# Attention value path: storing V unsplit, splitting it after the transpose, merged probability-by-value matmuls, and a shifted unit schedule

A Trainium2 kernel in raw Bass, reviewed for correctness before it was run.

## The reference

~~~python
import math
import jax, jax.numpy as jnp
from jax import lax
import numpy as np
D_MODEL = 2048
BATCH = 1
SEQ = 1024
DEPTH = 1
CHUNK = 64
HEAD_DIM = 64
N_HEADS = 16
N_KV_HEADS = 2
GROUP = N_HEADS // N_KV_HEADS
ATTN_WIDTH = N_HEADS * HEAD_DIM
KV_WIDTH = N_KV_HEADS * HEAD_DIM
WINDOW = 128
WINDOW_CHUNKS = WINDOW // CHUNK
BAND = WINDOW_CHUNKS * CHUNK
N_BUCKETS = 32
MAX_DISTANCE = 128
CONV_WIDTH = D_MODEL // 2
CONV_K = 3
D_MIX = ATTN_WIDTH + CONV_WIDTH
SPLIT_SIZES = (ATTN_WIDTH, KV_WIDTH, KV_WIDTH, ATTN_WIDTH,
               CONV_WIDTH, CONV_WIDTH, CONV_WIDTH, CONV_WIDTH)
SPLIT_POINTS = tuple(int(s) for s in np.cumsum(SPLIT_SIZES)[:-1])
IN_COLS = int(sum(SPLIT_SIZES))
EPS = 1e-6
NEG = -1e30
kernel_name = "hymba_swa_sink_shortconv_t5bias"
def rmsnorm(x, w):
    xf = x.astype(jnp.float32)
    y = xf * lax.rsqrt(jnp.mean(xf * xf, axis=-1, keepdims=True) + EPS)
    return (y * w.astype(jnp.float32)).astype(x.dtype)
def t5_bucket(rel):
    n = -rel
    half = N_BUCKETS // 2
    ret = (n < 0).astype(np.int32) * half
    n = np.abs(n)
    max_exact = half // 2
    nf = np.maximum(n, 1).astype(np.float32)
    large = max_exact + (np.log(nf / max_exact) / math.log(MAX_DISTANCE / max_exact)
                         * (half - max_exact)).astype(np.int32)
    large = np.minimum(large, half - 1)
    return ret + np.where(n < max_exact, n, large).astype(np.int32)
def band_bias(rel_bias):
    i = np.arange(CHUNK)[:, None]
    j = np.arange(BAND)[None, :]
    rel = j - (WINDOW_CHUNKS - 1) * CHUNK - i
    bucket = jnp.asarray(t5_bucket(rel))
    b = jnp.take(rel_bias.astype(jnp.float32), bucket, axis=0)
    return jnp.transpose(b, (2, 0, 1)).reshape(N_KV_HEADS, GROUP, CHUNK, BAND)
def make_band(t):
    parts = []
    for s in reversed(range(WINDOW_CHUNKS)):
        if s == 0:
            parts.append(t)
        else:
            pad = [(0, 0)] * t.ndim
            pad[1] = (s, 0)
            parts.append(jnp.pad(t, pad)[:, :-s])
    return jnp.concatenate(parts, axis=2)
def swa_sink_attention(q, k, v, sinks, rel_bias):
    b_, s_, _ = q.shape
    nc = s_ // CHUNK
    q = q.reshape(b_, nc, CHUNK, N_KV_HEADS, GROUP, HEAD_DIM)
    kb = make_band(k.reshape(b_, nc, CHUNK, N_KV_HEADS, HEAD_DIM))
    vb = make_band(v.reshape(b_, nc, CHUNK, N_KV_HEADS, HEAD_DIM))
    logits = jnp.einsum('bnqkgd,bnskd->bnkgqs', q, kb).astype(jnp.float32)
    logits = logits * (1.0 / math.sqrt(HEAD_DIM)) + band_bias(rel_bias)[None, None]
    key_back = (WINDOW_CHUNKS - 1) - jnp.arange(BAND) // CHUNK
    valid = jnp.arange(nc)[:, None] >= key_back[None, :]
    logits = jnp.where(valid[None, :, None, None, None, :], logits, NEG)
    sink = sinks.astype(jnp.float32).reshape(1, 1, N_KV_HEADS, GROUP, 1, 1)
    m = jnp.maximum(jnp.max(logits, axis=-1, keepdims=True), sink)
    p = jnp.exp(logits - m)
    denom = jnp.sum(p, axis=-1, keepdims=True) + jnp.exp(sink - m)
    p = (p / denom).astype(vb.dtype)
    o = jnp.einsum('bnkgqs,bnskd->bnqkgd', p, vb)
    return o.reshape(b_, s_, ATTN_WIDTH)
def short_gated_conv(h, c_gate, b_gate, conv_w, conv_b):
    u = c_gate * h
    up = jnp.pad(u, ((0, 0), (CONV_K - 1, 0), (0, 0)))
    s_ = u.shape[1]
    y = conv_b
    for t in range(CONV_K):
        y = y + conv_w[t] * up[:, t:t + s_]
    return b_gate * y
def setup_inputs(seed: int = 0) -> dict:
    key = jax.random.key(seed)
    ks = jax.random.split(key, 9)
    f32 = jnp.float32
    x = jax.random.normal(ks[0], (BATCH, SEQ, D_MODEL), f32)
    norm_w = 1.0 + 0.02 * jax.random.normal(ks[1], (DEPTH, D_MODEL), f32)
    w_in = jax.random.normal(ks[2], (DEPTH, D_MODEL, IN_COLS), f32) * D_MODEL ** -0.5
    sinks = jax.random.normal(ks[3], (DEPTH, N_HEADS), f32)
    conv_w = jax.random.normal(ks[4], (DEPTH, CONV_K, CONV_WIDTH), f32) * CONV_K ** -0.5
    conv_b = 0.01 * jax.random.normal(ks[5], (DEPTH, CONV_WIDTH), f32)
    w_out = jax.random.normal(ks[6], (DEPTH, D_MIX, D_MODEL), f32) * D_MIX ** -0.5
    rel_bias = 0.5 * jax.random.normal(ks[7], (N_BUCKETS, N_HEADS), f32)
    final_norm_w = 1.0 + 0.02 * jax.random.normal(ks[8], (D_MODEL,), f32)
    return {"x": x, "norm_w": norm_w, "w_in": w_in, "sinks": sinks,
            "conv_w": conv_w, "conv_b": conv_b, "w_out": w_out,
            "rel_bias": rel_bias, "final_norm_w": final_norm_w}
def reference(x, norm_w, w_in, sinks, conv_w, conv_b, w_out, rel_bias, final_norm_w):
    for l in range(DEPTH):
        hn = rmsnorm(x, norm_w[l])
        proj = jnp.einsum('bsd,de->bse', hn, w_in[l])
        q, k, v, g_attn, h, c_gate, b_gate, g_conv = jnp.split(proj, SPLIT_POINTS, axis=-1)
        attn = swa_sink_attention(q, k, v, sinks[l], rel_bias)
        conv = short_gated_conv(h, c_gate, b_gate, conv_w[l], conv_b[l])
        mixed = jnp.concatenate([attn * jax.nn.silu(g_attn),
                                 conv * jax.nn.silu(g_conv)], axis=-1)
        x = x + jnp.einsum('bse,ed->bsd', mixed, w_out[l])
    return rmsnorm(x, final_norm_w)
_drawn_inputs = setup_inputs
def setup_inputs(seed=0):
    import zlib
    import numpy as np
    out = dict(_drawn_inputs(seed))
    spreads = {}
    factors = {'norm_w': 3.449, 'sinks': 64.0, 'conv_b': 61.587, 'final_norm_w': 8.186, 'rel_bias': 5.706}
    for name, (base, spread) in spreads.items():
        noise = np.random.default_rng([zlib.crc32(name.encode()), seed]).standard_normal(out[name].shape)
        drawn = base * np.exp(spread * noise) if base else spread * noise
        out[name] = __import__('jax').numpy.asarray(drawn.astype(out[name].dtype))
    for name, factor in factors.items():
        out[name] = (out[name] * factor).astype(out[name].dtype)
    return out
~~~

## The kernel before

This version passed the check below.

Parts that the change does not touch are left out, as marked.

~~~python
import math
from contextlib import ExitStack
import numpy as np
import concourse.bass as bass
from concourse import mybir
F32 = mybir.dt.float32
F32R = mybir.dt.float32r
ALU = mybir.AluOpType
ACT = mybir.ActivationFunctionType
AX_X = mybir.AxisListType.X
P = 128
D = 2048
S = 1024
CHUNK = 64
HEAD = 64
BAND = 2 * CHUNK
HEADS = 16
KVH = 2
PAIRS = HEADS // KVH // 2
ATTN = HEADS * HEAD
CONV = 1024
TAPS = 3
BUCKETS = 32
MAX_DISTANCE = 128
EPS = 1e-6
NEG = -1e30
SCALE = 1.0 / math.sqrt(HEAD)
REL = 192
LB = BAND + 1
N = 512
ST = S // P
KT = D // P
HK = KT // 2
QP = HK // 2
UNITS = S // CHUNK * KVH
GROUPS = CONV // P
K_ROW = ATTN
V_ROW = ATTN + KVH * HEAD
QKV_TILES = V_ROW // P + 1
GATE_COL = QKV_TILES * P
CONV_COL = GATE_COL + ATTN
GATES, QKV, CONV0, OUT0, OUT1 = 0, 1, 2, 6, 7
BLOCKS = 8
ORDER = [(2, 1, 3, 6, 7, 5, 4)] + [(2, 1, 6, 7, 5, 3, 4)] * 5 + [(1, 2, 3, 6, 7, 5, 4), (2, 1, 6, 7, 5, 3, 4)]
AT = [{p: i for i, p in enumerate(o)} for o in ORDER]
ON_CHIP = (GATES, OUT0)
W_HOME = {1: (0, 0), 2: (0, 1), 3: (0, 1), 6: (0, 0), 7: (0, 0), 5: (1, 0), 4: (1, 1)}
X_HOME = {1: (0, 0), 2: (0, 1), 3: (1, 1), 6: (1, 1), 7: (0, 0), 5: (1, 0), 4: (0, 1)}
WIDE = (4, 5, 4, 4, 4, 4, 4, 4)
LEN = 7 * QP
STEPS = BLOCKS * LEN
NW = 3
XH = 5
TAIL = 2
COPIED = [(o[0], 3, 7) if b in ON_CHIP else (o[0], 6, 7) for b, o in enumerate(ORDER)]
ADDED = [(o[1], 6, 5, 4) if b in ON_CHIP else (o[1], 5, 3, 4) for b, o in enumerate(ORDER)]
UNIT0 = CONV0 * LEN + 5
UNIT = 12
def at(b, p, q=0):
    return b * LEN + AT[b][p] * QP + q
def place(n):
    return n // LEN, ORDER[n // LEN][n % LEN // QP], n % QP
def copy_count(b, p, t):
# ... lines 64 to 68 left out
BANK, BANK_BEFORE = {}, {}
# ... lines 70 to 106 left out
X_PLACE, X_BEFORE, X_TURN, S_TURN = {}, {}, {}, {}
# ... lines 108 to 132 left out
XORD = [0, 1, 2, 3, 7, 4, 5, 6]
LATER = ([(t, g) for g in (0, 1) for t in range(4)]
         + [(t, g) for t in XORD[4:] for g in (2, 3)] + [(t, g) for t in XORD[4:] for g in (0, 1)])
TURNED = [(t, g) for t in range(4) for g in (2, 3)] + LATER
PLACED = [(t, g) for g in (2, 3) for t in range(4)] + LATER
TURNED_AT = {tg: i for i, tg in enumerate(TURNED)}
PLACED_AT = {tg: i for i, tg in enumerate(PLACED)}
ACT_PLACED = PLACED[-ST:]
TURN_BANK = {tg: i if i < 8 else 4 + i % 4 if i < 16 else 6 + i % 2 for i, tg in enumerate(PLACED)}
SQUARE_AT = {(1, 2): 7, (2, 1): 4, (2, 3): 5, (3, 2): 6}
VAR_AT = {(2, 0): 7, (2, 2): 4, (3, 0): 5, (3, 3): 6}
SCALE_HI_AT = {(2, 2): 7, (3, 2): 4, (4, 0): 5, (4, 2): 6}
SCALE_LO_AT = {(4, 1): 7, (4, 2): 4, (5, 1): 5, (5, 2): 6}
TURN_AT = {(3, 0): (7, 2), (4, 0): (4, 2), (4, 2): (5, 2), (5, 0): (6, 2),
           (5, 2): (7, 0), (6, 0): (4, 0), (6, 2): (5, 0), (7, 0): (6, 0)}
PLACE_AT = {(n, q + 1): tg for (n, q), tg in TURN_AT.items()}
# ... lines 149 to 161 left out
def build(nc, x, norm_w, w_in, sinks, conv_w, conv_b, w_out, rel_bias, final_norm_w, one_hot, out):
    ctx = ExitStack()
    with ctx:
        def sem(name):
            return ctx.enter_context(nc.semaphore(name))
        def sb(name, shape, offset, dt=F32):
            return nc.alloc_sbuf_tensor_at(name, shape, dt, offset=16512 + offset)[(slice(None),) * len(shape)]
        qkv_park = nc.dram_tensor("qkv_park", [2, QKV_TILES * P, CHUNK + S], F32, kind="Internal").ap()
        gate_park = nc.dram_tensor("gate_park", [ATTN, S], F32, kind="Internal").ap()
        mix_park = nc.dram_tensor("mix_park", [ATTN + CONV, S], F32, kind="Internal").ap()
        rel_park = nc.dram_tensor("rel_park", [HEADS, CHUNK, REL], F32, kind="Internal").ap()
        x_park = nc.dram_tensor("x_park", [2, LEN, P, 2, 2 * N], F32, kind="Internal").ap()
        y_park = nc.dram_tensor("y_park", [S, 2 * N], F32, kind="Internal").ap()
        KB = 1024
        raw = sb("raw", [P, 2, KT, N], 0)
        e = sb("e", [P, 4, 4, N], 64 * KB)
        Z = 96 * KB
        z = sb("z", [P, 2, KT, N], Z)
        w_ring = sb("w_ring", [P, NW, 2, 2, N], 160 * KB, F32R)
        X = 184 * KB
        x_main = sb("x_main", [P, XH, 2, N], X, F32R)
        x_far = [sb(f"x_far{i}", [P, 2, 2, N], Z + (48 + 8 * i) * KB, F32R) for i in range(2)]
        M = 204 * KB
# ... lines 185 to 195 left out
        x_raw = sb("x_raw", [P, 2, KT, P], Z)
        e_more = sb("e_more", [P, 4, N], Z + 16 * KB)
        stage = sb("stage", [P, 4, N], Z + 24 * KB)
        xw = sb("xw", [P, 2, 2, HK, P], Z + 32 * KB, F32R)
        stage_more = sb("stage_more", [P, N], X + 16 * KB)
        rel_rows = sb("rel_rows", [BUCKETS, HEADS], X + 18 * KB)
        hot_rows = sb("hot_rows", [BUCKETS, REL], X + 18 * KB + 64)
        rel_tab = sb("rel_tab", [HEADS, REL], X + 18 * KB + 832)
        zeros = sb("zeros", [P, CHUNK], X + 18 * KB + 1600)
        bias = sb("bias", [P, HEADS // 2, BAND], Z)
        logits = [sb(f"logits{i}", [P, PAIRS, LB], Z + 4096 + 2080 * i) for i in range(KVH)]
        probs = sb("probs", [P, PAIRS, LB], Z + 8256)
        v_win = sb("v_win", [P, 2, BAND], Z + 10336)
        g_cur = sb("g_cur", [P, PAIRS, CHUNK], Z + 11360)
        o_mix = sb("o_mix", [P, PAIRS, CHUNK], Z + 12384)
        o_lo = sb("o_lo", [P, PAIRS, CHUNK], Z + 13408)
        q_cur = sb("q_cur", [P, PAIRS * 2, CHUNK], Z + 14432, F32R)
        k_cur = sb("k_cur", [P, 2, BAND], Z + 16480, F32R)
        pt_hi = sb("pt_hi", [P, N], Z + 17504, F32R)
        pt_lo = sb("pt_lo", [P, N], Z + 19552, F32R)
        v_cur = sb("v_cur", [P, KVH, 3, HEAD], Z + 21600, F32R)
        u_buf = sb("u_buf", [P, 2, 2 + S], Z + 32 * KB - 32)
        y_buf = sb("y_buf", [P, 2, S], Z + 40 * KB)
        resid = [z[:, 0, 4 * i:4 * i + 4, :] for i in (0, 2, 3, 1)]
        y_back = [raw[:, 1, 0:HK, :].rearrange("p (t a) c -> p t (a c)", t=4),
                  z[:, 1, 0:HK, :].rearrange("p (t a) c -> p t (a c)", t=4)]
        final_row = raw[:, 0, 0:4, :].rearrange("p a c -> p (a c)")
# ... lines 223 to 229 left out
        row_inv = small[:, 36:40]
        y_ssq = small[:, 40:48]
        y_var = small[:, 48:56]
        y_rstd = small[:, 56:64]
        sink_row = small[:, 64:80]
        banks = ctx.enter_context(nc.psum_tensor("banks", [P, 8, N], F32))
        o_ps = banks[:, 5, :].rearrange("p (a j k) -> p a j k", a=2, j=PAIRS)
        logit_ps = banks[:, 6:8, :].rearrange("p b (j c k) -> p (b j) c k", j=PAIRS // 2, c=2)
        pt_ps = banks[:, 6, :]
        v_ps = banks[:, 7, :]
        constants_made = sem("constants_made")
        rows_loaded = sem("rows_loaded")
        rows_turned = sem("rows_turned")
# ... lines 243 to 298 left out
        inv_ready = sem("inv_ready")
        probs_ready = sem("probs_ready")
        probs_turned = sem("probs_turned")
        pt_hi_ready = sem("pt_hi_ready")
        pt_lo_ready = sem("pt_lo_ready")
        v_turned = sem("v_turned")
        v_ready = sem("v_ready")
        pv_done = sem("pv_done")
        o_lo_ready = sem("o_lo_ready")
        o_summed = sem("o_summed")
        o_ready = sem("o_ready")
        o_stored = sem("o_stored")
        conv_step = sem("conv_step")
# ... lines 312 to 363 left out
        def _(sp):
# ... lines 365 to 391 left out
            def load_x(n):
# ... lines 393 to 405 left out
                k = x_pair(n)
                to = x_main[:, 2 * k:2 * k + 2, :, :] if k < 2 else x_far[k - 2]
                sp.dma_start(to.rearrange("p i a c -> p (i a c)").bitcast(F32),
                             x_park[0 if made == GATES else 1, at(made, p, q) % LEN].rearrange("p i c -> p (i c)")
                             ).then_inc(x_loaded[k], 16)
            def store_gate(i, c, h):
                sp.wait_ge(gate_ready, 2 * i + 2)
                sp.dma_start(gate_v[:, 4 * c:4 * c + 4, h * N:(h + 1) * N], e[:, (0, 2, 3, 1)[2 * c + h], :, :]
                             ).then_inc(gate_stored[i], 16)
            def store_qkv(i, c, h):
                sp.wait_ge(qkv_lo_ready, 2 * i + 2)
                for part in range(2):
                    to = qkv_v[:, part, :, CHUNK + h * N:CHUNK + (h + 1) * N]
                    four, fifth = (stage[:, :, :], stage_more[:, :]) if part == 0 else (e[:, i, :, :], e_more[:, i, :])
                    sp.dma_start(to[:, 4 * c:4 * c + 4, :], four).then_inc(qkv_stored, 16)
                    sp.dma_start(to[:, K_ROW // P + c, :], fifth).then_inc(qkv_stored, 16)
            def load_rel():
                sp.wait_ge(step_done, LEN)
                sp.wait_ge(x_stored[0][4], S_TURN[LEN - 1, 1][1])
                sp.dma_start(rel_rows, rel_bias).then_inc(rel_loaded, 16)
                sp.dma_start(hot_rows, one_hot).then_inc(rel_loaded, 16)
                sp.dma_start(sink_row, bass.AP(tensor=sinks.tensor, offset=0, ap=[[0, P], [1, HEADS]])
                             ).then_inc(sinks_loaded, 16)
            def store_rel():
                sp.wait_ge(zeros_ready, 1)
                for c in range(2):
                    for m in (K_ROW // P, V_ROW // P):
                        sp.dma_start(qkv_v[:, c, m, 0:CHUNK], zeros).then_inc(pad_stored, 16)
                sp.wait_ge(rel_copied, 1)
                sp.dma_start(rel_park, rel_tab.unsqueeze(1).to_broadcast([HEADS, CHUNK, REL])).then_inc(rel_stored, 16)
            def load_bias():
                sp.wait_ge(rel_stored, 16)
                sp.wait_ge(pad_stored, 64)
                sp.wait_ge(qkv_stored, 16 * 16)
                sp.wait_ge(step_done, CONV0 * LEN)
                for par in range(2):
                    sp.dma_start(bias[par * CHUNK:(par + 1) * CHUNK, :, :],
                                 bass.AP(tensor=rel_park.tensor, offset=par * CHUNK * REL + CHUNK - 1,
                                         ap=[[REL - 1, CHUNK], [2 * CHUNK * REL, HEADS // 2], [1, BAND]])
                                 ).then_inc(bias_loaded, 16)
            def load_qk(u):
                if u > 0:
                    sp.wait_ge(qk_done, u)
                chunk, kv = u // 2, u % 2
                for c in range(2):
                    half = slice(c * HEAD, (c + 1) * HEAD)
                    sp.dma_start(q_cur[half, :, :].bitcast(F32),
                                 qkv_head[:, c, kv * PAIRS * 2:(kv + 1) * PAIRS * 2,
                                          (chunk + 1) * CHUNK:(chunk + 2) * CHUNK]).then_inc(qk_loaded, 16)
                    sp.dma_start(k_cur[half, :, :].bitcast(F32),
                                 qkv_head[:, :, K_ROW // HEAD + kv, chunk * CHUNK:chunk * CHUNK + BAND]
                                 ).then_inc(qk_loaded, 16)
            def load_v(chunk):
                if chunk > 0:
                    sp.wait_ge(v_turned, chunk)
                sp.dma_start(v_win, qkv_v[:, :, V_ROW // P, chunk * CHUNK:chunk * CHUNK + BAND]).then_inc(v_loaded, 16)
            def load_g(u):
                if u > 0:
                    sp.wait_ge(o_ready, u)
                sp.dma_start(g_cur, gate_v[:, (u % 2) * PAIRS:(u % 2 + 1) * PAIRS,
                                           u // 2 * CHUNK:(u // 2 + 1) * CHUNK]).then_inc(g_loaded, 16)
            def store_o(u):
                sp.wait_ge(o_ready, u + 1)
                sp.dma_start(mix_v[:, (u % 2) * PAIRS:(u % 2 + 1) * PAIRS, u // 2 * CHUNK:(u // 2 + 1) * CHUNK], o_mix
                             ).then_inc(o_stored, 16)
            def store_conv(b, h):
# ... lines 472 to 475 left out
            def load_mix(h, j):
                k = slice(2 * j, 2 * j + 2)
                sp.wait_ge(o_stored, 16 * UNITS)
                if j >= QP:
                    sp.wait_ge(conv_stored[h], 16 * (j - QP + 1))
# ... lines 481 to 536 left out
            for n in range(-3, STEPS):
# ... lines 538 to 542 left out
                i = AT[b][p]
                for quarter in range(4):
                    u, o = unit_at(n, quarter)
                    if o == 1:
                        if u + 1 < UNITS:
                            load_qk(u + 1)
                    elif o == 2:
                        if 0 < u <= UNITS:
                            store_o(u - 1)
                        if u < UNITS:
                            load_g(u)
                    elif o == 9 and u % 2 == 0 and u // 2 + 1 < UNITS // KVH:
                        load_v(u // 2 + 1)
                    if b == GATES:
# ... lines 557 to 645 left out
        def _(pool):
            pool.memset(ident[:, :], 0.0).then_inc(constants_made, 1)
            pool.memset(minus_half, -0.5).then_inc(constants_made, 1)
            pool.wait_ge(constants_made, 1)
# ... lines 650 to 665 left out
            def more_s2():
                pool.wait_ge(more_lo_ready, AT[QKV][1] + 1)
                pool.wait_ge(more_s_ready, 1)
                pool.tensor_tensor(a11, a21, a11, ALU.subtract).then_inc(more_s_ready, 1)
            def more_s4():
                pool.wait_ge(more_lo_ready, AT[QKV][2] + 1)
                pool.wait_ge(more_s_ready, 2)
                pool.tensor_tensor(a12, a12, a11, ALU.subtract).then_inc(more_s_ready, 1)
            def more_s3():
                pool.wait_ge(more_lo_ready, AT[QKV][6] + 1)
                pool.wait_ge(more_s_ready, 3)
                pool.tensor_tensor(a11, a22, a11, ALU.subtract).then_inc(more_s_ready, 1)
            def store_y(i, c, h):
                p = (ORDER[OUT0][1], 5, 5, 4)[i]
# ... lines 680 to 725 left out
        def _(act):
            def w_hi(n):
# ... lines 728 to 741 left out
                k = h * HK + 2 * q
                act.activation(w_ring[:, n % NW, :, 0, :], raw[:, c, k:k + 2, :], ACT.Copy).then_inc(w_hi_ready, 1)
            def x_hi(n, i):
                b, p, q = place(n)
# ... lines 746 to 761 left out
                for was, j in X_BEFORE[n, i]:
                    act.wait_ge(step_done, was + 1)
                    if was // LEN in ON_CHIP:
                        act.wait_ge(x_stored[was // LEN == OUT0][S_TURN[was, j][0]], S_TURN[was, j][1])
                act.activation(x_halves(n)[i][:, 0, :], z[:, h, kt16, :], ACT.Copy).then_inc(x_hi_ready, 1)
            def square_x(t):
                act.wait_ge(x_tile_loaded[(0, 1, 2, 3, 1, 2, 3, 4)[t]], 32 if 4 <= t < 7 else 16)
# ... lines 769 to 785 left out
            def copy_out(b, p, t):
                to = (0, 2, 3)[COPIED[b].index(p)]
                if t == 0:
                    if to == 0:
                        if b == GATES:
                            act.wait_ge(x_turned, TURNED_AT[0, 1] + 1)
                        elif b == QKV:
                            act.wait_ge(gate_ready, 8)
                            act.wait_ge(gate_stored[0], 16)
                        elif b == CONV0:
                            act.wait_ge(qkv_stored, 16 * 4)
                        elif b <= OUT0:
                            act.wait_ge(conv_step, conv_count(b - 1, 17))
                        else:
                            act.wait_ge(y_stored[0], 16)
                    elif to == 2:
                        if b == GATES:
                            act.wait_ge(x_turned, 4 * ST)
                        elif b == QKV:
                            act.wait_ge(gate_stored[2], 16)
                        elif b == CONV0:
                            act.wait_ge(qkv_stored, 16 * 12)
                        elif b <= OUT0:
                            act.wait_ge(conv_step, conv_count(b - 1, 20))
                        else:
                            act.wait_ge(y_stored[2], 16)
                    else:
                        if b == GATES:
                            act.wait_ge(x_turned, 4 * ST)
                        elif b == QKV:
                            act.wait_ge(gate_stored[3], 16)
                        elif b == CONV0:
                            act.wait_ge(qkv_stored, 16 * 16)
                        elif b <= OUT0:
                            act.wait_ge(conv_stored[0], 16 * (b - CONV0))
                        else:
                            act.wait_ge(y_stored[3], 16)
                if t < WIDE[b] - 1:
                    act.wait_ge(tile_done, tiles_done(b, p, t))
                else:
                    act.wait_ge(step_done, at(b, p, QP - 1) + 1)
                act.activation(e_tile(b, to, t), banks[:, BANK[b, p, t], :], ACT.Copy).then_inc(copy_ready, 1)
            def tanh_gate(i, half):
                to = (1, 0, 0, 0)[i]
# ... lines 830 to 837 left out
                pair = slice(2 * half, 2 * half + 2)
                act.activation(e[:, to, pair, :], e[:, i, pair, :], ACT.Tanh, scale=0.5).then_inc(gate_tanh, 1)
            def more_hi(p):
                i = AT[QKV][p]
# ... lines 842 to 852 left out
                if i >= 2:
                    act.wait_ge(step_done, at(QKV, ORDER[QKV][i - 2], QP - 1) + 1)
                act.activation(xw[:, i % 2, 0, :, :], x_raw[:, c, h * HK:(h + 1) * HK, :], ACT.Copy
                               ).then_inc(more_hi_ready, 1)
            def qkv_hi(i):
                act.wait_ge(sum_ready, sum_count(QKV, (ORDER[QKV][1], 5, 3, 4)[i], 4))
                if i == 0:
                    act.wait_ge(step_done, LEN)
                    act.wait_ge(x_stored[0][4], S_TURN[LEN - 1, 1][1])
                else:
                    act.wait_ge(qkv_stored, 16 * 4 * i)
                act.activation(stage[:, :, :].bitcast(F32R), e[:, i, :, :], ACT.Copy).then_inc(qkv_hi_ready, 1)
                act.activation(stage_more[:, :].bitcast(F32R), e_more[:, i, :], ACT.Copy).then_inc(qkv_hi_ready, 1)
            def exp_logits(u):
                act.wait_ge(min_ready, u + 1)
                if u > 0:
                    act.wait_ge(probs_turned, u)
                for j in range(PAIRS):
                    op = act.activation(probs[:, j, :], logits[u % 2][:, j, :], ACT.Exp, bias=row_min[:, j:j + 1],
                                        scale=-1.0, accum_out=row_sum[:, j:j + 1])
                op.then_inc(exp_done, 1)
            def turn_v(chunk):
                act.wait_ge(v_turned, chunk + 1)
                for i, c in enumerate((0, 1, 0)):
                    op = act.activation(v_cur[:, :, i, :], v_ps[:, c * P:(c + 1) * P].rearrange("p (h d) -> p h d", h=KVH),
                                        ACT.Copy)
                op.then_inc(v_ready, 1)
            def turn_p(u):
                act.wait_ge(probs_turned, u + 1)
                act.activation(pt_hi[:, :], pt_ps, ACT.Copy).then_inc(pt_hi_ready, 1)
            def move_o_lo(u):
                act.wait_ge(pv_done, u + 1)
                for par in range(2):
                    rows, other = (slice(i * HEAD, (i + 1) * HEAD) for i in (par, 1 - par))
                    op = act.activation(o_lo[rows, :, :], o_ps[other, par, :, :], ACT.Copy)
                op.then_inc(o_lo_ready, 1)
            def tanh_conv(b, h):
# ... lines 890 to 931 left out
            for n in range(STEPS):
                b, p, q = place(n)
                i = AT[b][p]
                for quarter in range(4):
                    if q == QP - 1 and quarter > 0 and p in COPIED[b]:
                        copy_out(b, p, quarter - 1)
                    if quarter == 0 and n > 0 and q == 0:
                        was_b, was_p, _ = place(n - 1)
                        if was_p in COPIED[was_b]:
                            for t in range(3, WIDE[was_b]):
                                copy_out(was_b, was_p, t)
                    u, o = unit_at(n, quarter)
                    if o == 0 and 0 < u <= UNITS:
                        move_o_lo(u - 1)
                    elif 0 <= u < UNITS:
                        if o == 3:
                            exp_logits(u)
                        elif o == 8:
                            if u % 2 == 0:
                                turn_v(u // 2)
                            turn_p(u)
                    if quarter == 0:
                        l = 2 * n + 3
                        if l < 2 * STEPS and l // (2 * LEN) in ON_CHIP:
# ... lines 956 to 1023 left out
        def _(dve):
            def w_lo(n):
# ... lines 1026 to 1029 left out
                dve.tensor_tensor(w_ring[:, n % NW, :, 1, :], raw[:, c, k:k + 2, :], w_ring[:, n % NW, :, 0, :],
                                  ALU.subtract).then_inc(w_lo_ready, 1)
            def x_lo(n, i):
                b, p, q = place(n)
# ... lines 1034 to 1053 left out
            def s2(b, q):
                k = slice(2 * q, 2 * q + 2)
                dve.wait_ge(w_lo_ready, at(b, 1, q) + 1)
                dve.wait_ge(s1_ready, QP * b + q + 1)
                dve.tensor_tensor(raw[:, 0, k, :], raw[:, 1, k, :], raw[:, 0, k, :], ALU.subtract).then_inc(s2_ready, 1)
            def s4(b, q):
                k, high = slice(2 * q, 2 * q + 2), slice(HK + 2 * q, HK + 2 * q + 2)
                dve.wait_ge(w_lo_ready, at(b, 2, q) + 1)
                dve.wait_ge(s2_ready, QP * b + q + 1)
                dve.tensor_tensor(raw[:, 0, high, :], raw[:, 0, high, :], raw[:, 0, k, :], ALU.subtract).then_inc(s4_ready, 1)
            def s3(b, q):
                k, high = slice(2 * q, 2 * q + 2), slice(HK + 2 * q, HK + 2 * q + 2)
                dve.wait_ge(w_lo_ready, at(b, 6, q) + 1)
                dve.wait_ge(s4_ready, QP * b + q + 1)
                dve.tensor_tensor(raw[:, 0, k, :], raw[:, 1, high, :], raw[:, 0, k, :], ALU.subtract).then_inc(s3_ready, 1)
            def t1(b, q):
                k = slice(2 * q, 2 * q + 2)
                if b == GATES:
                    dve.wait_ge(hn_act_ready, ACT_PLACED.index((6, q // 2)) + 1)
                else:
                    dve.wait_ge(mix_loaded[q], 16)
                    dve.wait_ge(mix_loaded[8 + q], 16)
                dve.tensor_tensor(z[:, 1, k, :], z[:, 1, k, :], z[:, 0, k, :], ALU.subtract).then_inc(t1_ready, 1)
            def t2(b, q):
                k, high = slice(2 * q, 2 * q + 2), slice(HK + 2 * q, HK + 2 * q + 2)
                dve.wait_ge(x_lo_ready, x_index(at(b, 3, q), 1) + 1)
                dve.wait_ge(t1_ready, (QP if b == OUT0 else 0) + q + 1)
                dve.tensor_tensor(z[:, 1, high, :], z[:, 1, high, :], z[:, 1, k, :], ALU.subtract).then_inc(t2_ready, 1)
            def t3(b, q):
                k, high = slice(2 * q, 2 * q + 2), slice(HK + 2 * q, HK + 2 * q + 2)
                dve.wait_ge(x_lo_ready, x_index(at(b, 1, q), 1) + 1)
                dve.wait_ge(t2_ready, (QP if b == OUT0 else 0) + q + 1)
                dve.tensor_tensor(z[:, 0, k, :], z[:, 1, high, :], z[:, 0, k, :], ALU.subtract).then_inc(t3_ready, 1)
            def t4(b, q):
                high = slice(HK + 2 * q, HK + 2 * q + 2)
                dve.wait_ge(x_lo_ready, x_index(at(b, 2, q), 1) + 1)
                dve.wait_ge(t2_ready, (QP if b == OUT0 else 0) + q + 1)
                dve.tensor_tensor(z[:, 0, high, :], z[:, 1, high, :], z[:, 0, high, :], ALU.subtract).then_inc(t4_ready, 1)
            def sums(b, p, t):
                if t == 0 and p == 5:
                    if b == QKV:
                        dve.wait_ge(gate_stored[1], 16)
                    elif b == CONV0:
                        dve.wait_ge(qkv_stored, 16 * 8)
                    elif CONV0 < b <= OUT0:
                        dve.wait_ge(conv_stored[1], 16 * (b - CONV0))
                    elif b == OUT1:
                        dve.wait_ge(y_stored[1], 16)
                if b == OUT1 and p == 4 and t == 3:
                    dve.wait_ge(step_done, STEPS - TAIL + 1)
# ... lines 1104 to 1128 left out
                else:
                    dve.wait_ge(sum_ready, sum_count(b, 5, t))
                    if b == OUT1:
                        dve.wait_ge(resid_added[3], 2)
                    dve.tensor_tensor(e3, e3, ps, ALU.subtract).then_inc(sum_ready, 1)
            def silu_gate(i, half):
                at_tanh = (1, 0, 0, 0)[i]
# ... lines 1136 to 1139 left out
            def more_lo(p):
                i = AT[QKV][p]
                c, h = W_HOME[p]
                dve.wait_ge(more_hi_ready, i + 1)
                dve.tensor_tensor(xw[:, i % 2, 1, :, :], x_raw[:, c, h * HK:(h + 1) * HK, :], xw[:, i % 2, 0, :, :],
                                  ALU.subtract).then_inc(more_lo_ready, 1)
            def qkv_lo(i):
                dve.wait_ge(qkv_hi_ready, 2 * i + 2)
                dve.tensor_tensor(e[:, i, :, :].bitcast(F32R), e[:, i, :, :], stage[:, :, :], ALU.subtract
                                  ).then_inc(qkv_lo_ready, 1)
                dve.tensor_tensor(e_more[:, i, :].bitcast(F32R), e_more[:, i, :], stage_more[:, :], ALU.subtract
                                  ).then_inc(qkv_lo_ready, 1)
            def relative_table():
                dve.wait_ge(step_done, LEN)
                dve.wait_ge(x_stored[0][4], S_TURN[LEN - 1, 1][1])
                dve.memset(zeros, 0.0).then_inc(zeros_ready, 1)
                dve.wait_ge(rel_turned, 1)
                dve.tensor_scalar(rel_tab, banks[0:HEADS, 6, 0:REL], -1.0, None, ALU.mult).then_inc(rel_copied, 1)
            def attention_setup():
                dve.wait_ge(qkv_stored, 16 * 16)
                dve.wait_ge(step_done, CONV0 * LEN)
                for kv in range(KVH):
                    dve.memset(logits[kv][:, :, 0:CHUNK], -NEG).then_inc(edges_written, 1)
                dve.wait_ge(sinks_loaded, 16)
                for kv in range(KVH):
                    for par in range(2):
                        rows = slice(par * CHUNK, (par + 1) * CHUNK)
                        sink = sink_row[rows, :].rearrange("p (v j a) -> p v j a", v=KVH, a=2)[:, kv, :, par]
                        dve.tensor_scalar(logits[kv][rows, :, BAND], sink, -1.0, None, ALU.mult).then_inc(edges_written, 1)
                dve.memset(u_buf[:, :, 0:2], 0.0).then_inc(edges_written, 1)
            def shift_logits(u):
# ... lines 1171 to 1185 left out
                if u < 2:
                    dve.wait_ge(edges_written, 3 * KVH)
                if u > 0:
                    dve.wait_ge(exp_done, u)
                dve.tensor_reduce(row_min, logits[kv][:, :, :], AX_X, ALU.min).then_inc(min_ready, 1)
            def normalise(u):
                dve.wait_ge(exp_done, u + 1)
                dve.reciprocal(row_inv, row_sum).then_inc(inv_ready, 1)
                dve.wait_ge(inv_ready, u + 1)
                dve.tensor_tensor(probs[:, :, 0:BAND], probs[:, :, 0:BAND],
                                  row_inv.unsqueeze(2).to_broadcast([P, PAIRS, BAND]), ALU.mult
                                  ).then_inc(probs_ready, 1)
            def turn_p_lo(u):
                dve.wait_ge(pt_hi_ready, u + 1)
                dve.tensor_tensor(pt_lo[:, :], pt_ps, pt_hi[:, :], ALU.subtract).then_inc(pt_lo_ready, 1)
            def gate_output(u):
                dve.wait_ge(o_lo_ready, u + 1)
                if u > 0:
                    dve.wait_ge(o_stored, u * 16)
                for par in range(2):
                    rows = slice(par * HEAD, (par + 1) * HEAD)
                    op = dve.tensor_tensor(o_mix[rows, :, :], o_ps[rows, par, :, :], o_lo[rows, :, :], ALU.add)
                op.then_inc(o_summed, 1)
                dve.wait_ge(o_summed, u + 1)
# ... lines 1210 to 1212 left out
            def conv_u(b, h):
                src = 2 if h else 0
                if b == CONV0:
                    dve.wait_ge(edges_written, 3 * KVH + 1)
                dve.wait_ge(sum_ready, sum_count(b, 3 if h else 1, 3))
                dve.tensor_tensor(u_buf[:, :, 2 + h * N:2 + (h + 1) * N], e[:, src, 2:4, :], e[:, src, 0:2, :], ALU.mult
# ... lines 1219 to 1285 left out
            dve.wait_ge(rows_turned, 1)
            dve.tensor_copy(cols[:, :], banks[:, 7, 0:(TAPS + 1) * GROUPS + KT]).then_inc(cols_ready, 1)
            dve.wait_ge(cols_ready, 1)
            scale_x_hi(0)
# ... lines 1290 to 1298 left out
            for n in range(STEPS):
                b, p, q = place(n)
                i = AT[b][p]
                for quarter in range(4):
# ... lines 1303 to 1313 left out
                    u, o = unit_at(n, quarter)
                    if 0 <= u < UNITS:
                        if o == 1:
                            shift_logits(u)
                        elif o == 4:
                            normalise(u)
                        elif o == 9:
                            turn_p_lo(u)
                    if o == 2 and 0 < u <= UNITS:
                        gate_output(u - 1)
                    if quarter == 1:
                        if n + 2 < STEPS:
                            w_lo(n + 2)
                        l = 2 * n + 4
                        if l < 2 * STEPS and l // (2 * LEN) in ON_CHIP:
# ... lines 1329 to 1452 left out
        def _(pe):
# ... lines 1454 to 1473 left out
            def wait_bank(b, p, t):
# ... lines 1475 to 1483 left out
                if b == OUT0 and p in (1, 2):
                    pe.wait_ge(o_summed, UNITS)
                    pe.wait_ge(pt_lo_ready, UNITS)
            def product(b, p, kt, t, n):
                bank = banks[:, BANK[b, p, t], :]
# ... lines 1489 to 1510 left out
            def queries_by_keys(u):
# ... lines 1512 to 1515 left out
                else:
                    pe.wait_ge(pt_lo_ready, u)
                    pe.wait_ge(v_ready, (u - 1) // 2 + 1)
                for j in range(PAIRS):
                    op = pe.matmul(logit_ps[:, j, :, :].rearrange("p c k -> p (c k)"),
                                   q_cur[:, 2 * j:2 * j + 2, :].rearrange("p h s -> p (h s)"),
                                   k_cur[:, :, :].rearrange("p c k -> p (c k)"), start=True, stop=True)
                op.then_inc(qk_done, 1)
            def turn_probs(u):
                pe.wait_ge(logits_read, 2 * u + 2)
                if u % 2 == 0:
                    pe.wait_ge(v_loaded, u // 2 * 16 + 16)
                    for c in range(2):
                        op = pe.transpose(v_ps[:, c * P:(c + 1) * P], v_win[:, c, :], ident[:, :])
                    op.then_inc(v_turned, 1)
                pe.wait_ge(probs_ready, u + 1)
                for j in range(PAIRS):
                    op = pe.transpose(pt_ps[:, j * P:(j + 1) * P], probs[:, j, 0:BAND], ident[:, :])
                op.then_inc(probs_turned, 1)
            def probs_by_values(u):
                pe.wait_ge(pt_lo_ready, u + 1)
                pe.wait_ge(v_ready, u // 2 + 1)
                if u > 0:
                    pe.wait_ge(o_summed, u)
                for par in range(2):
                    v_pair = v_cur[:, u % 2, par:par + 2, :].rearrange("p a d -> p (a d)")
                    for i, pt in enumerate((pt_hi, pt_lo)):
                        heads = pt[:, :].rearrange("p (j a k) -> p j a k", j=PAIRS, a=2)[:, :, par, :]
                        op = pe.matmul(o_ps[:, par, :, :], v_pair, heads, start=(i == 0), stop=(i == 1))
                op.then_inc(pv_done, 1)
            def extras(n, quarter):
                if (n, quarter) in ((0, 2), (0, 3)):
                    for t in (2 * quarter - 4, 2 * quarter - 3):
                        turn_x(t, 0)
                if (n, quarter) in ((1, 1), (1, 3)):
                    for t in (quarter - 1, quarter):
# ... lines 1552 to 1556 left out
                if (n, quarter) == (QKV * LEN + 6, 0):
                    pe.wait_ge(rel_loaded, 32)
                    pe.wait_ge(sum_ready, sum_count(GATES, 4, 3))
                    pe.matmul(banks[0:HEADS, 6, 0:REL], rel_rows, hot_rows, start=True, stop=True
                              ).then_inc(rel_turned, 1)
                u, o = unit_at(n, quarter)
                if 0 <= u < UNITS:
                    if o == 0:
                        queries_by_keys(u)
                    elif o == 7:
                        turn_probs(u)
                    elif o == 11:
                        probs_by_values(u)
            pe.wait_ge(constants_made, 3)
            pe.wait_ge(rows_loaded, 16 * 5)
            rows = (TAPS + 1) * GROUPS + KT
            pe.transpose(banks[:, 7, 0:rows], setup_rows, ident[0:rows, 0:rows]).then_inc(rows_turned, 1)
            for i in range(8):
                turn_x(*TURNED[i])
# ... lines 1576 to 1597 left out
_INS = ["x", "norm_w", "w_in", "sinks", "conv_w", "conv_b", "w_out", "rel_bias", "final_norm_w"]
def kernel(**inputs):
# ... lines 1600 to 1607 left out
    for name, a in given.items():
        arrays[f"in_{name}_dram"] = a
        args.append(nc.dram_tensor(f"in_{name}_dram", a.shape, _mybir.dt.from_np(a.dtype), kind="ExternalInput").ap())
    args.append(nc.dram_tensor("out_0_dram", (1, S, D), F32, kind="ExternalOutput").ap())
# ... lines 1612 to 1615 left out
~~~

## The change

The V rows of the QKV projection are now parked in DRAM once in plain fp32. Each chunk is transposed once on TensorE and split into float32r high and low parts on chip, by ScalarE then VectorE, as the probabilities already are. Because the two output-row halves are summed afterwards, one stationary (high, low) pair serves both head parities, so probability-by-value becomes two 512-column matmuls instead of four smaller ones. The store, pad and conversion counts shrink to match. The second half of each attention unit moves one quarter step later to make room for the extra VectorE stage.

~~~diff
--- before.py
+++ after.py
@@ -53,8 +53,11 @@
 XH = 5
 TAIL = 2
 COPIED = [(o[0], 3, 7) if b in ON_CHIP else (o[0], 6, 7) for b, o in enumerate(ORDER)]
 ADDED = [(o[1], 6, 5, 4) if b in ON_CHIP else (o[1], 5, 3, 4) for b, o in enumerate(ORDER)]
+QKV_KEYS = (True, False, True, False)
+QKV_PARTS = (2, 3, 5, 6)
+QKV_STORES = (4, 7, 11, 14)
 UNIT0 = CONV0 * LEN + 5
 UNIT = 12
 def at(b, p, q=0):
     return b * LEN + AT[b][p] * QP + q
@@ -204,17 +207,17 @@
         zeros = sb("zeros", [P, CHUNK], X + 18 * KB + 1600)
         bias = sb("bias", [P, HEADS // 2, BAND], Z)
         logits = [sb(f"logits{i}", [P, PAIRS, LB], Z + 4096 + 2080 * i) for i in range(KVH)]
         probs = sb("probs", [P, PAIRS, LB], Z + 8256)
-        v_win = sb("v_win", [P, 2, BAND], Z + 10336)
+        v_win = sb("v_win", [P, BAND], Z + 10336)
         g_cur = sb("g_cur", [P, PAIRS, CHUNK], Z + 11360)
         o_mix = sb("o_mix", [P, PAIRS, CHUNK], Z + 12384)
         o_lo = sb("o_lo", [P, PAIRS, CHUNK], Z + 13408)
         q_cur = sb("q_cur", [P, PAIRS * 2, CHUNK], Z + 14432, F32R)
         k_cur = sb("k_cur", [P, 2, BAND], Z + 16480, F32R)
         pt_hi = sb("pt_hi", [P, N], Z + 17504, F32R)
         pt_lo = sb("pt_lo", [P, N], Z + 19552, F32R)
-        v_cur = sb("v_cur", [P, KVH, 3, HEAD], Z + 21600, F32R)
+        v_cur = sb("v_cur", [P, KVH, 2, HEAD], Z + 21600, F32R)
         u_buf = sb("u_buf", [P, 2, 2 + S], Z + 32 * KB - 32)
         y_buf = sb("y_buf", [P, 2, S], Z + 40 * KB)
         resid = [z[:, 0, 4 * i:4 * i + 4, :] for i in (0, 2, 3, 1)]
         y_back = [raw[:, 1, 0:HK, :].rearrange("p (t a) c -> p t (a c)", t=4),
@@ -232,9 +235,9 @@
         y_var = small[:, 48:56]
         y_rstd = small[:, 56:64]
         sink_row = small[:, 64:80]
         banks = ctx.enter_context(nc.psum_tensor("banks", [P, 8, N], F32))
-        o_ps = banks[:, 5, :].rearrange("p (a j k) -> p a j k", a=2, j=PAIRS)
+        o_ps = banks[:, 5, :].rearrange("p (j a k) -> p a j k", a=2, j=PAIRS)
         logit_ps = banks[:, 6:8, :].rearrange("p b (j c k) -> p (b j) c k", j=PAIRS // 2, c=2)
         pt_ps = banks[:, 6, :]
         v_ps = banks[:, 7, :]
         constants_made = sem("constants_made")
@@ -301,8 +304,9 @@
         probs_turned = sem("probs_turned")
         pt_hi_ready = sem("pt_hi_ready")
         pt_lo_ready = sem("pt_lo_ready")
         v_turned = sem("v_turned")
+        v_hi_ready = sem("v_hi_ready")
         v_ready = sem("v_ready")
         pv_done = sem("pv_done")
         o_lo_ready = sem("o_lo_ready")
         o_summed = sem("o_summed")
@@ -412,14 +416,17 @@
                 sp.wait_ge(gate_ready, 2 * i + 2)
                 sp.dma_start(gate_v[:, 4 * c:4 * c + 4, h * N:(h + 1) * N], e[:, (0, 2, 3, 1)[2 * c + h], :, :]
                              ).then_inc(gate_stored[i], 16)
             def store_qkv(i, c, h):
-                sp.wait_ge(qkv_lo_ready, 2 * i + 2)
+                sp.wait_ge(qkv_lo_ready, QKV_PARTS[i])
                 for part in range(2):
                     to = qkv_v[:, part, :, CHUNK + h * N:CHUNK + (h + 1) * N]
                     four, fifth = (stage[:, :, :], stage_more[:, :]) if part == 0 else (e[:, i, :, :], e_more[:, i, :])
                     sp.dma_start(to[:, 4 * c:4 * c + 4, :], four).then_inc(qkv_stored, 16)
-                    sp.dma_start(to[:, K_ROW // P + c, :], fifth).then_inc(qkv_stored, 16)
+                    if c == 0:
+                        sp.dma_start(to[:, K_ROW // P, :], fifth).then_inc(qkv_stored, 16)
+                    elif part == 0:
+                        sp.dma_start(to[:, V_ROW // P, :], e_more[:, i, :]).then_inc(qkv_stored, 16)
             def load_rel():
                 sp.wait_ge(step_done, LEN)
                 sp.wait_ge(x_stored[0][4], S_TURN[LEN - 1, 1][1])
                 sp.dma_start(rel_rows, rel_bias).then_inc(rel_loaded, 16)
@@ -427,17 +434,16 @@
                 sp.dma_start(sink_row, bass.AP(tensor=sinks.tensor, offset=0, ap=[[0, P], [1, HEADS]])
                              ).then_inc(sinks_loaded, 16)
             def store_rel():
                 sp.wait_ge(zeros_ready, 1)
-                for c in range(2):
-                    for m in (K_ROW // P, V_ROW // P):
-                        sp.dma_start(qkv_v[:, c, m, 0:CHUNK], zeros).then_inc(pad_stored, 16)
+                for c, m in ((0, K_ROW // P), (1, K_ROW // P), (0, V_ROW // P)):
+                    sp.dma_start(qkv_v[:, c, m, 0:CHUNK], zeros).then_inc(pad_stored, 16)
                 sp.wait_ge(rel_copied, 1)
                 sp.dma_start(rel_park, rel_tab.unsqueeze(1).to_broadcast([HEADS, CHUNK, REL])).then_inc(rel_stored, 16)
             def load_bias():
                 sp.wait_ge(rel_stored, 16)
-                sp.wait_ge(pad_stored, 64)
-                sp.wait_ge(qkv_stored, 16 * 16)
+                sp.wait_ge(pad_stored, 48)
+                sp.wait_ge(qkv_stored, 16 * QKV_STORES[3])
                 sp.wait_ge(step_done, CONV0 * LEN)
                 for par in range(2):
                     sp.dma_start(bias[par * CHUNK:(par + 1) * CHUNK, :, :],
                                  bass.AP(tensor=rel_park.tensor, offset=par * CHUNK * REL + CHUNK - 1,
@@ -457,9 +463,9 @@
                                  ).then_inc(qk_loaded, 16)
             def load_v(chunk):
                 if chunk > 0:
                     sp.wait_ge(v_turned, chunk)
-                sp.dma_start(v_win, qkv_v[:, :, V_ROW // P, chunk * CHUNK:chunk * CHUNK + BAND]).then_inc(v_loaded, 16)
+                sp.dma_start(v_win, qkv_v[:, 0, V_ROW // P, chunk * CHUNK:chunk * CHUNK + BAND]).then_inc(v_loaded, 16)
             def load_g(u):
                 if u > 0:
                     sp.wait_ge(o_ready, u)
                 sp.dma_start(g_cur, gate_v[:, (u % 2) * PAIRS:(u % 2 + 1) * PAIRS,
@@ -545,9 +551,9 @@
                     u, o = unit_at(n, quarter)
                     if o == 1:
                         if u + 1 < UNITS:
                             load_qk(u + 1)
-                    elif o == 2:
+                    elif o == 3:
                         if 0 < u <= UNITS:
                             store_o(u - 1)
                         if u < UNITS:
                             load_g(u)
@@ -792,9 +798,9 @@
                         elif b == QKV:
                             act.wait_ge(gate_ready, 8)
                             act.wait_ge(gate_stored[0], 16)
                         elif b == CONV0:
-                            act.wait_ge(qkv_stored, 16 * 4)
+                            act.wait_ge(qkv_stored, 16 * QKV_STORES[0])
                         elif b <= OUT0:
                             act.wait_ge(conv_step, conv_count(b - 1, 17))
                         else:
                             act.wait_ge(y_stored[0], 16)
@@ -803,9 +809,9 @@
                             act.wait_ge(x_turned, 4 * ST)
                         elif b == QKV:
                             act.wait_ge(gate_stored[2], 16)
                         elif b == CONV0:
-                            act.wait_ge(qkv_stored, 16 * 12)
+                            act.wait_ge(qkv_stored, 16 * QKV_STORES[2])
                         elif b <= OUT0:
                             act.wait_ge(conv_step, conv_count(b - 1, 20))
                         else:
                             act.wait_ge(y_stored[2], 16)
@@ -814,9 +820,9 @@
                             act.wait_ge(x_turned, 4 * ST)
                         elif b == QKV:
                             act.wait_ge(gate_stored[3], 16)
                         elif b == CONV0:
-                            act.wait_ge(qkv_stored, 16 * 16)
+                            act.wait_ge(qkv_stored, 16 * QKV_STORES[3])
                         elif b <= OUT0:
                             act.wait_ge(conv_stored[0], 16 * (b - CONV0))
                         else:
                             act.wait_ge(y_stored[3], 16)
@@ -859,11 +865,12 @@
                 if i == 0:
                     act.wait_ge(step_done, LEN)
                     act.wait_ge(x_stored[0][4], S_TURN[LEN - 1, 1][1])
                 else:
-                    act.wait_ge(qkv_stored, 16 * 4 * i)
+                    act.wait_ge(qkv_stored, 16 * QKV_STORES[i - 1])
                 act.activation(stage[:, :, :].bitcast(F32R), e[:, i, :, :], ACT.Copy).then_inc(qkv_hi_ready, 1)
-                act.activation(stage_more[:, :].bitcast(F32R), e_more[:, i, :], ACT.Copy).then_inc(qkv_hi_ready, 1)
+                if QKV_KEYS[i]:
+                    act.activation(stage_more[:, :].bitcast(F32R), e_more[:, i, :], ACT.Copy).then_inc(qkv_hi_ready, 1)
             def exp_logits(u):
                 act.wait_ge(min_ready, u + 1)
                 if u > 0:
                     act.wait_ge(probs_turned, u)
@@ -872,12 +879,10 @@
                                         scale=-1.0, accum_out=row_sum[:, j:j + 1])
                 op.then_inc(exp_done, 1)
             def turn_v(chunk):
                 act.wait_ge(v_turned, chunk + 1)
-                for i, c in enumerate((0, 1, 0)):
-                    op = act.activation(v_cur[:, :, i, :], v_ps[:, c * P:(c + 1) * P].rearrange("p (h d) -> p h d", h=KVH),
-                                        ACT.Copy)
-                op.then_inc(v_ready, 1)
+                act.activation(v_cur[:, :, 0, :], v_ps[:, 0:P].rearrange("p (h d) -> p h d", h=KVH), ACT.Copy
+                               ).then_inc(v_hi_ready, 1)
             def turn_p(u):
                 act.wait_ge(probs_turned, u + 1)
                 act.activation(pt_hi[:, :], pt_ps, ACT.Copy).then_inc(pt_hi_ready, 1)
             def move_o_lo(u):
@@ -940,14 +945,14 @@
                         if was_p in COPIED[was_b]:
                             for t in range(3, WIDE[was_b]):
                                 copy_out(was_b, was_p, t)
                     u, o = unit_at(n, quarter)
-                    if o == 0 and 0 < u <= UNITS:
+                    if o == 1 and 0 < u <= UNITS:
                         move_o_lo(u - 1)
                     elif 0 <= u < UNITS:
                         if o == 3:
                             exp_logits(u)
-                        elif o == 8:
+                        elif o == 9:
                             if u % 2 == 0:
                                 turn_v(u // 2)
                             turn_p(u)
                     if quarter == 0:
@@ -1093,9 +1098,9 @@
                 if t == 0 and p == 5:
                     if b == QKV:
                         dve.wait_ge(gate_stored[1], 16)
                     elif b == CONV0:
-                        dve.wait_ge(qkv_stored, 16 * 8)
+                        dve.wait_ge(qkv_stored, 16 * QKV_STORES[1])
                     elif CONV0 < b <= OUT0:
                         dve.wait_ge(conv_stored[1], 16 * (b - CONV0))
                     elif b == OUT1:
                         dve.wait_ge(y_stored[1], 16)
@@ -1143,21 +1148,22 @@
                 dve.wait_ge(more_hi_ready, i + 1)
                 dve.tensor_tensor(xw[:, i % 2, 1, :, :], x_raw[:, c, h * HK:(h + 1) * HK, :], xw[:, i % 2, 0, :, :],
                                   ALU.subtract).then_inc(more_lo_ready, 1)
             def qkv_lo(i):
-                dve.wait_ge(qkv_hi_ready, 2 * i + 2)
+                dve.wait_ge(qkv_hi_ready, QKV_PARTS[i])
                 dve.tensor_tensor(e[:, i, :, :].bitcast(F32R), e[:, i, :, :], stage[:, :, :], ALU.subtract
                                   ).then_inc(qkv_lo_ready, 1)
-                dve.tensor_tensor(e_more[:, i, :].bitcast(F32R), e_more[:, i, :], stage_more[:, :], ALU.subtract
-                                  ).then_inc(qkv_lo_ready, 1)
+                if QKV_KEYS[i]:
+                    dve.tensor_tensor(e_more[:, i, :].bitcast(F32R), e_more[:, i, :], stage_more[:, :], ALU.subtract
+                                      ).then_inc(qkv_lo_ready, 1)
             def relative_table():
                 dve.wait_ge(step_done, LEN)
                 dve.wait_ge(x_stored[0][4], S_TURN[LEN - 1, 1][1])
                 dve.memset(zeros, 0.0).then_inc(zeros_ready, 1)
                 dve.wait_ge(rel_turned, 1)
                 dve.tensor_scalar(rel_tab, banks[0:HEADS, 6, 0:REL], -1.0, None, ALU.mult).then_inc(rel_copied, 1)
             def attention_setup():
-                dve.wait_ge(qkv_stored, 16 * 16)
+                dve.wait_ge(qkv_stored, 16 * QKV_STORES[3])
                 dve.wait_ge(step_done, CONV0 * LEN)
                 for kv in range(KVH):
                     dve.memset(logits[kv][:, :, 0:CHUNK], -NEG).then_inc(edges_written, 1)
                 dve.wait_ge(sinks_loaded, 16)
@@ -1194,8 +1200,12 @@
                 dve.wait_ge(inv_ready, u + 1)
                 dve.tensor_tensor(probs[:, :, 0:BAND], probs[:, :, 0:BAND],
                                   row_inv.unsqueeze(2).to_broadcast([P, PAIRS, BAND]), ALU.mult
                                   ).then_inc(probs_ready, 1)
+            def turn_v_lo(chunk):
+                dve.wait_ge(v_hi_ready, chunk + 1)
+                dve.tensor_tensor(v_cur[:, :, 1, :], v_ps[:, 0:P].rearrange("p (h d) -> p h d", h=KVH), v_cur[:, :, 0, :],
+                                  ALU.subtract).then_inc(v_ready, 1)
             def turn_p_lo(u):
                 dve.wait_ge(pt_hi_ready, u + 1)
                 dve.tensor_tensor(pt_lo[:, :], pt_ps, pt_hi[:, :], ALU.subtract).then_inc(pt_lo_ready, 1)
             def gate_output(u):
@@ -1316,11 +1326,13 @@
                         if o == 1:
                             shift_logits(u)
                         elif o == 4:
                             normalise(u)
-                        elif o == 9:
+                        elif o == 10:
+                            if u % 2 == 0:
+                                turn_v_lo(u // 2)
                             turn_p_lo(u)
-                    if o == 2 and 0 < u <= UNITS:
+                    if o == 3 and 0 < u <= UNITS:
                         gate_output(u - 1)
                     if quarter == 1:
                         if n + 2 < STEPS:
                             w_lo(n + 2)
@@ -1524,11 +1536,9 @@
             def turn_probs(u):
                 pe.wait_ge(logits_read, 2 * u + 2)
                 if u % 2 == 0:
                     pe.wait_ge(v_loaded, u // 2 * 16 + 16)
-                    for c in range(2):
-                        op = pe.transpose(v_ps[:, c * P:(c + 1) * P], v_win[:, c, :], ident[:, :])
-                    op.then_inc(v_turned, 1)
+                    pe.transpose(v_ps[:, 0:P], v_win[:, :], ident[:, :]).then_inc(v_turned, 1)
                 pe.wait_ge(probs_ready, u + 1)
                 for j in range(PAIRS):
                     op = pe.transpose(pt_ps[:, j * P:(j + 1) * P], probs[:, j, 0:BAND], ident[:, :])
                 op.then_inc(probs_turned, 1)
@@ -1536,14 +1546,11 @@
                 pe.wait_ge(pt_lo_ready, u + 1)
                 pe.wait_ge(v_ready, u // 2 + 1)
                 if u > 0:
                     pe.wait_ge(o_summed, u)
-                for par in range(2):
-                    v_pair = v_cur[:, u % 2, par:par + 2, :].rearrange("p a d -> p (a d)")
-                    for i, pt in enumerate((pt_hi, pt_lo)):
-                        heads = pt[:, :].rearrange("p (j a k) -> p j a k", j=PAIRS, a=2)[:, :, par, :]
-                        op = pe.matmul(o_ps[:, par, :, :], v_pair, heads, start=(i == 0), stop=(i == 1))
-                op.then_inc(pv_done, 1)
+                v_pair = v_cur[:, u % 2, :, :].rearrange("p a d -> p (a d)")
+                pe.matmul(banks[:, 5, :], v_pair, pt_hi[:, :], start=True, stop=False)
+                pe.matmul(banks[:, 5, :], v_pair, pt_lo[:, :], start=False, stop=True).then_inc(pv_done, 1)
             def extras(n, quarter):
                 if (n, quarter) in ((0, 2), (0, 3)):
                     for t in (2 * quarter - 4, 2 * quarter - 3):
                         turn_x(t, 0)
@@ -1559,15 +1566,15 @@
                     pe.wait_ge(sum_ready, sum_count(GATES, 4, 3))
                     pe.matmul(banks[0:HEADS, 6, 0:REL], rel_rows, hot_rows, start=True, stop=True
                               ).then_inc(rel_turned, 1)
                 u, o = unit_at(n, quarter)
+                if o == 0 and 0 < u <= UNITS:
+                    probs_by_values(u - 1)
                 if 0 <= u < UNITS:
                     if o == 0:
                         queries_by_keys(u)
-                    elif o == 7:
+                    elif o == 8:
                         turn_probs(u)
-                    elif o == 11:
-                        probs_by_values(u)
             pe.wait_ge(constants_made, 3)
             pe.wait_ge(rows_loaded, 16 * 5)
             rows = (TAPS + 1) * GROUPS + KT
             pe.transpose(banks[:, 7, 0:rows], setup_rows, ident[0:rows, 0:rows]).then_inc(rows_turned, 1)
~~~

## The check

The check is the build for the chip, then a run in the instruction-level simulator with its race detector on. The run must end, and the outputs must be finite and agree with the reference within bounds. The ways it can end:

A. it passes
B. a data race: two accesses to the same memory (SBUF, PSUM or DRAM) that nothing orders, a PSUM bank conflict among them
C. a semaphore race: a wait that different increments can meet, or an increment or clear that is not ordered with a wait and can change what the wait sees
D. deadlock or hang: instructions wait on each other for ever, whether the build finds the cycle, the simulator stops, or the run times out
E. NaN or inf turns up in an output or on the way
F. wrong values: finite, but they differ from the reference by more than the check allows
G. a read of memory that was never written or still holds another tile's data, or an access out of bounds
H. the build refuses the kernel: no space, an operand or instruction that the hardware rules do not allow, or a check of the builder such as low-precision accumulation
I. the chip stops the program with an error

## The review, before the run

**Store and split counts.** The fifth tile is K when `c == 0` and V when `c == 1`. The sums build e0=C11, e1=C22, e2=C12, e3=C21, which gives c = 0,1,0,1 and matches `QKV_KEYS`.
- Conversions per part are 2,1,2,1, cumulative 2,3,5,6, which is `QKV_PARTS`.
- Stores are 4,3,4,3, cumulative 4,7,11,14, which is `QKV_STORES`.
- Every visible `qkv_stored` wait was converted. No visible wait still asks for 256 when the total is 224.
- Pads are three DMAs against `wait_ge(pad_stored, 48)`. The dropped low V pad is no longer read.

**Ambiguous DMA counts.** Stores of part i need `qkv_lo_ready`, hence `qkv_hi(i)`, which waits on `16 * QKV_STORES[i - 1]`. No later store can fill an earlier wait.

**Unsplit V in `e_more`.** The conversions on ScalarE and VectorE no longer touch `e_more` for i = 1, 3. The chain sum → `sum_ready` → `qkv_hi` → `qkv_lo` → SP still orders the last sum before the DMA. e1 and e3 are final by then. `v_cur` and `k_cur` overlay `e_more`, but `load_bias` and `attention_setup` wait for all 14 stores first.

**`v_ps` and `v_cur`.**
- PE transposes and increments `v_turned`. ScalarE writes slot 0 and increments `v_hi_ready`. VectorE writes slot 1 and increments `v_ready`. PE waits `v_ready >= u // 2 + 1`, so both writes are ordered transitively.
- Bank 7 is rewritten by `queries_by_keys`, which waits for `v_ready` and `pt_lo_ready`; these follow both readers.
- Overwriting `v_cur` is safe because `probs_by_values(u - 1)` precedes the next `v_turned` on the in-order PE.
- ScalarE and VectorE never read one bank together: `turn_v_lo` is on bank 7 while `turn_p` is on bank 6.

**Bank 5 layout.** `pt_hi` columns run (j, parity, k). The matmul now writes all 512 in that order, and `o_ps` is rearranged as `(j a k)`. Rows 0–63 hold high·p and rows 64–127 hold low·p for both parities. For parity 1, `gate_output` adds the low rows in place to the high rows moved by `move_o_lo`, which is the same sum. The pair is start then accumulate, with nothing between on that bank, and 512 fp32 columns fill exactly one bank. Per the Trainium skill's "PSUM — Partial Sum Buffer", that is the limit for one matmul. The rewrite waits for `o_summed`, after both readers.

**Schedule.** The late stages all move by one:

| Stage | Engine | Offset |
|---|---|---|
| `turn_probs` | PE | 8 |
| `turn_p` | ACT | 9 |
| `turn_p_lo` | DVE | 10 |
| `probs_by_values` | PE | 12 (0 of next unit) |
| `move_o_lo` | ACT | 13 |
| `gate_output` | DVE | 15 |
| `store_o` | SP | 15 |

- `queries_by_keys(u)` at 12 needs DVE 10.
- `load_v` at SP 9 needs PE 8.
- `gate_output(u-1)` needs `load_g(u-1)`, issued twelve quarters before it.
- The last unit drains through the `0 < u <= UNITS` guards at step 157, before OUT0 at step 168.

**Least trusted place.** `move_o_lo` now follows a same-quarter `copy_out` on ScalarE. The two meet at steps 67, 115, 127 and 151. At 115 `copy_out` waits for `conv_count(3, 17)`, at 127 for `conv_stored[0]`, at 151 for `conv_count(4, 20)`. A deadlock would need the convolution work behind one of those waits to sit after `gate_output` on VectorE, or after `store_o` on SP, in that same step. Those placements are not shown. The waits concern the previous block's results, so they should already be met. `unit_at` must also yield offset 3 for u = UNITS. The guards suggest a plain divmod with no upper cut.

**Operands and numerics.** `v_win` is [128,128] on both DMA sides. `turn_v_lo` has one PSUM input and a float32r output, as `turn_p_lo` does. The fp32 transpose is the one already used for probabilities. High plus low keeps the old precision. The smaller tiles fit their old slots, and one semaphore is added.

Chances: A 86%, B 3%, C 1%, D 5%, E 1%, F 2%, G 1%, H 1%, I 0%.

Forecast: A.

## The result

The version passed the check. It also gave the right result on a Trainium2 chip.

## Which parts matter

Each of these was run through the same check:

- the change without its part at lines 1320 to 1569 (from `elif o == 9:`) of the kernel before: was refused by the build ("IndexError: too many indices for AP: access pattern is 2-dimensional, but 3 were indexed /   line 1462, in build: @block.tensor /   line 1590, in _: extras(n, t)")

## Why

The version passed and gave the right result on a chip. What follows is traced from the printed lines. No variant named as a slip was run unless stated.

**Counts.** The fifth tile is K for parts 0 and 2 and V for parts 1 and 3, following the `(0, 2, 3, 1)[2 * c + h]` order in `store_gate`.
- Conversions run 2, 1, 2, 1, so `QKV_PARTS` is 2, 3, 5, 6.
- Stores run 4, 3, 4, 3, so `QKV_STORES` is 4, 7, 11, 14.
- `load_bias` and `attention_setup` wait for 224, which is the whole supply. The old 256 could never arrive.
- Likewise three pads give 48, and an old wait for 64 would hang.

**Unsplit V.** The DMA of `e_more[:, i, :]` waits on `QKV_PARTS[i]`. That count needs `qkv_lo(i)`, which needs `qkv_hi(i)`, which waits on the sums with `sum_count(..., 4)`. No conversion touches that row for i = 1 or 3, so the final sum is what gets stored.

**The split after the transpose.** PE raises `v_turned`, ScalarE writes slot 0 and raises `v_hi_ready`, and VectorE writes slot 1 and raises `v_ready`. PE still waits `pe.wait_ge(v_ready, u // 2 + 1)`. Had `v_ready` stayed on ScalarE's copy, that wait would not have covered slot 1. Its order before the matmul would have been left to the `pt_lo_ready` wait, which `turn_p_lo`, a later VectorE instruction, raises.

**Reuse one unit later.** `probs_by_values(u - 1)` now sits at offset 0, before `queries_by_keys(u)` and well before `turn_probs(u)` at 8. `turn_v` and `turn_p` overwrite `v_cur` and `pt_hi` only after `v_turned` and `probs_turned`. Those come later in PE's program than the matmuls that read the old contents.

**Bank 5.** One stationary (high, low) pair puts high·p in rows 0–63 and low·p in rows 64–127 for both parities. The columns follow `pt_hi`, so `o_ps` became `(j a k)`. For parity 1 `move_o_lo` now carries the high product instead of the low, and the addition is unchanged. Keeping `(a j k)` would have mixed heads into finite, wrong values. ScalarE's read ends before VectorE's through `o_lo_ready`, and the next write waits for `o_summed`.

**The run with a part left out.** Keeping the old code from line 1320 to 1569 was refused: "IndexError: too many indices for AP: access pattern is 2-dimensional, but 3 were indexed". The new `v_win` is `[P, BAND]`, while the old `turn_probs` indexes `v_win[:, c, :]`. This shows that the declaration and its use must change together. It stops at the build, so it tells nothing about the schedule shift, the layout or the counts.

**Not settled.** The evidence does not show whether the one-quarter shift was needed, nor how much slack it leaves. `unit_at`, `conv_count`, the filling of `BANK` and the convolution's placement are among the lines left out, so the absence of a cycle there rests on the pass.

## On a chip

The reported chip result was right, but it does not show other timings. The Trainium skill's page "PSUM — Partial Sum Buffer" says that colliding reads on the chip can return wrong data even when no error is raised, so the safety of banks 5 to 7 rests on the semaphore chains in the code.

## The review in hindsight

The forecast of A was right. Two steps decided it. One was recounting stores and conversions to 224 and 6 against every visible wait. The other was following rows 0–63 and 64–127 through `move_o_lo` for parity 1, where the moved half changes from low to high without changing the sum.

There is a real gap. The review listed only `move_o_lo` as newly following a same-quarter `copy_out`, at steps 67, 115, 127 and 151. `turn_v` and `turn_p` also moved, from offset 8 to 9, that is, from quarter 0 to quarter 1. If `unit_at` is the plain division the review assumed, offset 9 falls in step 63 + 3u, quarter 1. There `copy_out` precedes `turn_p` at steps 87, 99 and 123, with waits on `conv_count(2, 17)`, `conv_stored[0]` and `conv_count(3, 20)`. These needed the same deadlock check and did not get it.

For step 67 the review also did not name the wait, which is `16 * QKV_STORES[2]`. That is covered, because `load_bias` already needs all 14 stores.

## What to carry to other kernels

When a change makes some trips raise a semaphore fewer times than others, replace the closed-form wait by running totals and check every wait against the total supply. When a stage moves by one slot in an interleaved schedule, list for each engine every stage that moved and what now precedes it in the same slot. When a tile loses a dimension, change its declaration and all its uses together: the run with old uses was refused by the build.
